# A change to a kernel

A Trainium2 kernel in raw Bass. Each change is traced through the code before it is run; then its result is given, and at the end why.

## The inputs

From the reference program:

~~~python
D_MODEL = 1024
BATCH = 1
SEQ = 512
DEPTH = 2
N_A = DEPTH // 2
N_B = DEPTH - N_A
HEAD_DIM = 64
MEM_LEN = 256
N_MEM_HEADS = 4
MEM_WIDTH = N_MEM_HEADS * HEAD_DIM
MIX_WIDTH = D_MODEL - MEM_WIDTH
CONV_CH = MIX_WIDTH
CONV_WIDTH = 31
N_FOX_HEADS = MIX_WIDTH // HEAD_DIM
D_FF = 2816
FFN_CONV_WIDTH = 3
BLOCK_Q = 128
RMS_EPS = 1e-6
LN_EPS = 1e-5
GRID_W = 64
CHUNK = 128
Q_BLOCK = 128
D_A = D_MODEL // 2
H_A = 8
HD_A = D_A // H_A
D_B = D_MODEL // 2
H_B = D_B // HEAD_DIM
KV_HEADS = 2
Q_PER_KV = H_B // KV_HEADS
D_KV = KV_HEADS * HEAD_DIM
ROPE_AXIS_DIM = HEAD_DIM // 2
ROPE_THETA = 10000.0
EPS = 1e-6
SPLITS = (D_A, D_A, D_A, D_B, D_KV, D_KV, D_B)
D_IN = sum(SPLITS)
D_MIX = D_A + D_B
_drawn_inputs = setup_inputs
def setup_inputs(seed=0):
    out = dict(first_inputs(seed))
    for name, value in second_inputs(seed + 1).items():
        if name != "x":
            out[name + "_2"] = value
    return out
def setup_inputs(seed=0):
    import zlib
    import numpy as np
    out = dict(_drawn_inputs(seed))
    spreads = {}
    factors = {'ln_b': 2.724, 'g_mem': 6.029, 'ln_a_b_2': 3.948, 'q_norm_g_2': 8.0, 'k_norm_g_2': 8.0}
    for name, (base, spread) in spreads.items():
        noise = np.random.default_rng([zlib.crc32(name.encode()), seed]).standard_normal(out[name].shape)
        drawn = base * np.exp(spread * noise) if base else spread * noise
        out[name] = __import__('jax').numpy.asarray(drawn.astype(out[name].dtype))
    for name, factor in factors.items():
        out[name] = (out[name] * factor).astype(out[name].dtype)
    return out
~~~

## The kernel

This version passes the check below. Parts that the changes do not touch are left out, as marked.

~~~python
from contextlib import ExitStack
import concourse.bass as bass
from concourse import mybir
P = 128
T = 512
TM = 256
D = 1024
KT = D // P
HD = 64
MIX = 768
MT = MIX // P
CW = 31
# ... lines 13 to 21 left out
UNIT = KT * P
SLOTS = 4
LINE = 256
AHEAD = SLOTS - 1
# ... lines 26 to 38 left out
U_QM0 = U_MEM0 + 4
U_GLU = U_QM0 + 2
# ... lines 41 to 45 left out
QM_UNIT, Q_UNIT, F_UNIT = 0, 2, 2 + MT
K_UNIT = (9, 10, 12, 14, 16, 18)
V_UNIT = (11, 13, 15, 17, 19, 20)
B_UNITS = F_UNIT + 1 + 2 * MT
U_OUT1 = U_B + B_UNITS
U_UP1 = U_OUT1 + KT
U_DN1 = U_UP1 + UP_UNITS
U_IN2 = U_DN1 + DOWN_UNITS
# ... lines 54 to 60 stand in the diff
L2_UNITS = IN2_UNITS + KT
UNITS = U_IN2 + 2 * L2_UNITS
def accs_before(u):
    n = u
    for first in (U_DN0, U_DN1):
        inside = min(max(u - first, 0), DOWN_UNITS)
        n -= inside - inside // DOWN_PER_TILE
    return n
# ... lines 69 to 76 stand in the diff
                    ("qn0", 1), ("qn1", 1), ("kn0", 1), ("kn1", 1)):
        PARAMS[name] = at
# ... lines 79 to 84 stand in the diff
        self.sem, self.engine, self.n, self.at = sem, engine, 0, 0
    def did(self, ins):
        self.n += 1
        ins.then_inc(self.sem, 1)
        return ins
    def wait(self):
        self.engine.wait_ge(self.sem, self.at + self.n)
    def link(self, ins):
        self.did(ins)
        self.wait()
def two_blocks(nc, wstream, xT, memT, params, consts, rope, wsT, sbT, post_rows, out):
# ... lines 96 to 100 left out
    MUL, ADD, SUB = ALU.mult, ALU.add, ALU.subtract
    ctx = ExitStack()
    with ctx:
        start = (nc.sbuf_base + 31) // 32 * 32
        cursor = [start]
        def put(name, shape, dt, at=None):
# ... lines 107 to 110 left out
            where = cursor[0] if at is None else at
# ... lines 112 to 116 left out
        xs_hi = put("xs_hi", [P, KT, T], f32r)
        xs_lo = put("xs_lo", [P, KT, T], f32r)
        raw = [put(f"raw{s}", [P, UNIT], f32) for s in range(SLOTS)]
        w_hi = [put(f"w_hi{s}", [P, KT, P], f32r) for s in range(SLOTS)]
        w_lo = [put(f"w_lo{s}", [P, KT, P], f32r) for s in range(SLOTS)]
# ... lines 122 to 143 left out
        par = put("par", [P, N_PARAMS], f32)
        g_in = put("g_in", [P, KT], f32)
# ... lines 146 to 172 left out
        def col(name, k=0):
            return par[:, PARAMS[name] + k:PARAMS[name] + k + 1]
# ... lines 175 to 182 left out
        glu = take("glu", [P, MT, T + CW - 1])
# ... lines 184 to 188 left out
        mem_kv0 = take("mem_kv0", [P, 4, TM])
# ... lines 190 to 193 left out
        sqm_sum = take("sqm_sum", [P, TM])
        rstd_m = take("rstd_m", [P, TM])
        gate = [take(f"gate{i}", [P, T]) for i in range(2)]
# ... lines 197 to 226 left out
        banks = ctx.enter_context(nc.psum_tensor("banks", [P, 8, T], f32))
        two_banks = [banks[:, 2 * i:2 * i + 2, :] for i in range(4)]
        bank = [two_banks[i // 2][:, i % 2, :] for i in range(8)]
# ... lines 230 to 234 left out
        b_mix = bank[7]
# ... lines 236 to 242 left out
        def turned_head(k):
            return bank[2 + k % HEAD_BANKS][:, 0:HEAD]
# ... lines 245 to 247 left out
        b_first = bank[2:6]
        b_second = [bank[6], bank[7], bank[0], bank[1]]
        g_post = qk[:, 0:2, :]
        def x_tokens(q, c):
            return x[:, QT * c:QT * c + QT, q * P:(q + 1) * P]
        def w_rows(w, slot, half):
            return w[slot][:].rearrange("p k c -> p (k c)")[:, half * T:(half + 1) * T]
# ... lines 255 to 260 stand in the diff
        first_summed = sem("first_summed")
        ln_rows_up = sem("ln_rows_up")
        ln_rows_down = sem("ln_rows_down")
        x_in = [sem(f"x_in{i}") for i in range(4)]
        mem_in = [sem("mem_in0"), sem("mem_in1")]
        l2_in = sem("l2_in")
        unit_in = [sem(f"unit_in{s}") for s in range(SLOTS)]
        unit_hi = sem("unit_hi")
        unit_lo = sem("unit_lo")
        unit_used = sem("unit_used")
        acc_free = sem("acc_free")
        consts_b = sem("consts_b")
        g_in_ok = sem("g_in_ok")
        split_hi = sem("split_hi")
# ... lines 275 to 280 left out
        cast_down = sem("cast_down")
        x_new = sem("x_new")
        sum_up = sem("sum_up")
        dve_did = sem("dve_did")
# ... lines 285 to 298 left out
        vt_up = sem("vt_up")
# ... lines 300 to 331 left out
        xs_free = sem("xs_free")
# ... lines 333 to 343 left out
        def attention(name, heads, causal, q_of, k_of, v_of, pt, keys, gates, tile0, read, banks=tight):
# ... lines 345 to 359 left out
        def mem_attention(name, qm, kv, vm, pt, read, banks=tight):
# ... lines 361 to 365 left out
        (SP_A, SP_YA, SP_F0, SP_Q, SP_KV, SP_YF, SP_F1, SP_C0, SP_YC0, SP_C1, SP_C1_LAST, SP_YC1) = range(12)
        XF_A, XF_O0, XF_Q, XF_KV, XF_O1, XF_C = range(6)
        att_m0 = mem_attention("m0", qm0, mem_kv0, vm0, [pt0], lambda p: (o_down, p + 1), spaced)
# ... lines 369 to 408 left out
            count += tiles if name not in ("mem", "x", "ln") else 0
# ... lines 410 to 413 left out
        cast_no = {}
        count = 0
        for name in STATS:
            cast_no[name] = count
            count += 5 if name[:2] == "qk" else 1
        QK_ORDER = (4, 0, 1, 2, 3)
        def cast_bank(name, nth=0):
            if name[:2] == "qk":
                return bank[6 - nth % 2]
            return b_mix if name in ("ln0", "ln1") else bank[5] if name == "pre0" else bank[6]
        def x_parts(l, q, c):
            return 2 * QT * l + 2 * q + c + 1
        VT_M0, VT_M1, VT_F, VT_C0, VT_C1, VT_END = 0, 2, 4, 4 + MT, 5 + MT, 6 + MT
# ... lines 427 to 444 stand in the diff
            for u in range(groups * SLOTS, UNITS):
                sp.wait_ge(unit_lo, u - SLOTS + 1)
                sp.dma_start(raw[u % SLOTS][:], wstream[u]).then_inc(unit_in[u % SLOTS], 16)
            for q in range(QT):
                for c in range(2):
                    sp.wait_ge(x_new, x_parts(1, q, c))
                    sp.dma_start(out[:, q, c], o_sb(2 * q + c)).then_inc(out_done, 16)
            sp.wait_ge(out_done, 16 * KT)
        @block.gpsimd
        def _(pool):
            def low(s, u):
                pool.wait_ge(unit_hi, u + 1)
                nc.gpsimd.tensor_tensor(w_lo[s][:].rearrange("p k c -> p (k c)"), raw[s][:],
                                        w_hi[s][:].rearrange("p k c -> p (k c)").bitcast(f32),
                                        SUB).then_inc(unit_lo, 1)
# ... lines 460 to 470 left out
            def lows(first, end):
                n = (end - first) // SLOTS
                if n >= 2:
                    with pool.Fori(0, n) as g:
                        for j in range(SLOTS):
                            low((first + j) % SLOTS, g * SLOTS + first + j)
                    first += n * SLOTS
                for u in range(first, end):
                    low(u % SLOTS, u)
            def diagonals(t):
                if t >= 2:
                    pool.wait_ge(part_up, NQ * (t - 1))
                n, w0 = PE_TAPS[t], PARAMS["w_dw_a"] + t * CW + DVE_TAPS[t]
# ... lines 484 to 496 stand in the diff
                    for i in a_steps(j, k):
                        if i < att_m0.n:
                            scale_block(att_m0, i)
                if 6 <= j < 10:
                    diagonals(j - 4)
            lows(U_MEM1 + AHEAD, U_B + AHEAD)
            for j in range(B_UNITS):
                low((U_B + j + AHEAD) % SLOTS, U_B + j + AHEAD)
# ... lines 505 to 507 left out
            lows(U_OUT1 + AHEAD, U_IN2 + ATT_FIRST + AHEAD)
# ... lines 509 to 517 left out
        def _(act):
            A = nc.scalar.activation
            own = Tally(act_did, act)
            def high(u, g=0):
                s = u % SLOTS
                if u >= SLOTS:
                    act.wait_ge(unit_used, g * SLOTS + (u - SLOTS + 1))
                act.wait_ge(unit_in[s], g * 16 + (u // SLOTS + 1) * 16)
                A(w_hi[s][:].rearrange("p k c -> p (k c)"), raw[s][:], ACT.Copy).then_inc(unit_hi, 1)
# ... lines 527 to 530 left out
            def split(no, gain, source, ready=None):
                for k in range(KT):
# ... lines 533 to 535 left out
                    A(xs_hi[:, k, :], source(k), ACT.Copy, **kw).then_inc(split_hi, 1)
# ... lines 537 to 577 left out
            def odd_down(a, i):
# ... lines 579 to 583 left out
                A(pt_of(a, p)[1][:, 0:nt, qt * P:(qt + 1) * P], a.t[1][:, 0:nt * P].rearrange("p (k q) -> p k q", q=P),
                  ACT.Copy).then_inc(at_pt_odd, 1)
            def out_high(a):
                def hook(p):
                    act.wait_ge(at_o, 2 * (a.p0 + p) + 2)
                    A(xs_hi[:, a.tile0 + p, :], a.o[(a.p0 + p) % len(a.o)][:], ACT.Copy).then_inc(split_hi, 1)
                return hook
            def values_down(no, dst, src_bank):
                act.wait_ge(vt_up, no + 1)
                A(dst, src_bank, ACT.Copy).then_inc(vt_down, 1)
            def ffn(l, up, dn, name):
# ... lines 595 to 597 left out
                with act.Fori(0, FT // 2) as g:
                    for j in range(2):
# ... lines 600 to 604 left out
                        for e, (src, dst) in enumerate(((u_g, t_g), (u_v, t_v))):
                            act.wait_ge(acc_free, g * 4 + (acc0 + 2 * j + e + 1))
# ... lines 607 to 609 left out
                            A(dst[:], src[:, 2:T + 2], ACT.Identity, scale=par[:, bass.ds(ch * 3 + (w0 + 2), 1)],
                              bias=par[:, bass.ds(ch + b0, 1)]).then_inc(tap0, 1)
# ... lines 612 to 614 left out
                        A(hid_hi[:, pair, :], t_g[:], ACT.Copy).then_inc(h_hi, 1)
                for m in range(KT):
                    for c in range(DOWN_PER_TILE):
                        high_for(dn + m * DOWN_PER_TILE + c)
                    act.wait_ge(acc_free, accs_before(dn) + m + 1)
                    if l == 0:
                        square(name, m, x[:, m, :])
                        A(xs_hi[:, m, :], x[:, m, :], ACT.Copy, scale=col("g_mix1", m)).then_inc(split_hi, 1)
                    else:
# ... lines 624 to 658 stand in the diff
                for i in range(NQ):
                    act.wait_ge(part_up, NQ * t + i + 1)
                    A(part[i][:], b_part[i][:], ACT.Copy).then_inc(part_down, 1)
            def gate_sigmoid(t):
                act.wait_ge(acc_free, U_GLU + 2 * t + 2)
# ... lines 664 to 671 stand in the diff
                    parts_down(j - 7)
                for k in range(KT):
                    for i in a_steps(j, k):
                        if i < att_m0.n:
                            exponentials(att_m0, i)
                        if 1 <= i <= att_m0.n:
                            odd_down(att_m0, i - 1)
            gate_sigmoid(MT - 1)
            high_for(U_MEM1)
            for p in range(2):
                tile_free(XF_A, U_MEM1 - 1, p)
                act.wait_ge(o_down, p + 1)
                A(xs_hi[:, p, :], qm0[:, p, :], ACT.Copy).then_inc(split_hi, 1)
# ... lines 685 to 688 left out
            A(chan_sum[:], bank[2][:], ACT.Copy).then_inc(ln_rows_down, 1)
            for t in range(MT):
                act.wait_ge(s_cent, t + 1)
                A(glu[:, t, 0:T], conv[:, t, :], ACT.Square).then_inc(ln_squared, 1)
# ... lines 693 to 695 left out
            A(rstd_ln[:], bank[4][:], ACT.Copy).then_inc(ln_rows_down, 1)
            high_for(U_OUT0)
            for t in range(MT):
                act.wait_ge(s_norm, t + 1)
                own.link(A(conv[:, t, :], conv[:, t, :], ACT.Silu, scale=col("ln_g", t), bias=col("ln_b", t)))
                if t == 0:
                    act.wait_ge(unit_used, U_MEM1)
                A(xs_hi[:, 2 + t, :], conv[:, t, :], ACT.Copy).then_inc(split_hi, 1)
            residual(U_OUT0, "f0", "g_ffn0", XF_O0)
            ffn(0, U_UP0, U_DN0, "b")
            def kv_high(k):
                tile_free(XF_Q, U_B + F_UNIT - 1, k)
                A(xs_hi[:, k, :], x[:, k, :], ACT.Copy, scale=col("g_kv", k)).then_inc(split_hi, 1)
            def y_high(k):
                tile_free(XF_KV, U_B + B_UNITS - 1, k)
                act.wait_ge(o_down, 2 + k + 1)
                src = qm1[:, k, :] if k < 2 else qf[:, k - 2, :]
                A(xs_hi[:, k, :], src, ACT.Copy).then_inc(split_hi, 1)
            def y_high_late(p):
                act.wait_ge(at_o, 2 * (att_f.p0 + p) + 2)
                tile_free(XF_KV, U_B + B_UNITS - 1, 2 + p)
                A(xs_hi[:, 2 + p, :], att_f.o[0][:], ACT.Copy).then_inc(split_hi, 1)
            for j in range(B_UNITS):
# ... lines 719 to 722 left out
                if j == F_UNIT + 1:
                    act.wait_ge(acc_free, accs_before(U_B) + F_UNIT + 1)
# ... lines 725 to 753 left out
            for l in range(2):
# ... lines 755 to 760 left out
                if l == 1:
                    squares_of_x(2)
                    for k in range(KT):
# ... lines 764 to 766 left out
                        A(xs_hi[:, k, HEAD:T], turned_last(k), ACT.Copy,
                          scale=col("pre_g1", k)).then_inc(split_hi, 1)
                    squares_of_x(3)
                a = att_g[l]
                no = (SP_YC0, SP_YC1)[l]
# ... lines 772 to 795 left out
                for j in range(3, IN2_UNITS):
# ... lines 797 to 834 left out
                    for t in range(3) if j == 3 else (j - 1,) if j <= 5 else ():
                        A(sq_qk[:, t, :], qk[:, t, :], ACT.Square).then_inc(q_sq, 1)
                        A(qk[:, t, :], qk[:, t, :], ACT.Copy,
                          scale=col(f"qn{l}" if t < 4 else f"kn{l}")).then_inc(q_gain, 1)
# ... lines 839 to 877 left out
                if l == 0:
                    for k in range(KT):
                        act.wait_ge(turned, QT - 1 + max(k - HEAD_BANKS + 1, 0))
                        A(xs_hi[:, k, 0:HEAD], turned_head(k), ACT.Copy,
                          scale=col("pre_g1", k)).then_inc(split_hi, 1)
# ... lines 883 to 885 left out
        def _(dve):
            V = nc.vector
            own = Tally(dve_did, dve)
# ... lines 889 to 891 left out
            def scaled(dst, u, width=T, by=None, factor=None, bank=None):
                src = take_acc(u, accs_before(u))
                if bank is not None:
                    src = bank
                by = rstd if by is None else by
                p = dst.shape[0]
                if factor is None:
                    V.tensor_tensor(dst, src[0:p, 0:width], by[0:p, 0:width], MUL).then_inc(acc_free, 1)
                else:
                    V.scalar_tensor_tensor(out=dst, in0=src[0:p, 0:width], scalar=factor, in1=by[0:p, 0:width],
                                           op0=MUL, op1=MUL).then_inc(acc_free, 1)
# ... lines 903 to 908 left out
            def add_square(name, k):
                base = norm_at[name][1]
                dve.wait_ge(squared, base + k + 1)
                src = (sq_va if name in ("ln0", "ln1") else sq)[(base + k) % 2][:]
# ... lines 913 to 920 left out
            def invert(name):
                n = stat_no[name]
                if name[:2] == "qk":
                    w, channels, eps = 40, HD, EPS_2
                else:
                    w = QT
                    _, _, channels, eps = NORMS[norm_at[name][0]]
                if name == "mem":
                    w = 2
                if name == "fin":
                    w = 2 * QT
                if name == "pre1":
                    dve.wait_ge(x_ss_ok, QT)
                else:
                    dve.wait_ge(stat_up, up_no[name] + 1)
                if n:
                    dve.wait_ge(cast_up, cast_no[name])
                m, t = (b_mix[:, TM + 64 * i:TM + 64 * i + w] for i in range(2))
                r = small[:, 0:w]
                sums = b_mix[:, 0:w] if name != "pre1" else x_ss[:]
                if name == "ln":
                    channels *= Q
                own.link(V.tensor_scalar(m, sums, 1.0 / channels, eps, MUL, ADD))
                if name == "fin":
                    own.link(V.tensor_scalar(r[:, 0:QT], m[:, 0:QT], EPS_2, None, MUL))
                    own.link(V.scalar_tensor_tensor(out=m[:, QT:w], in0=sums[:, QT:w], scalar=1.0 / channels,
                                                    in1=r[:, 0:QT], op0=MUL, op1=ADD))
                own.link(V.tensor_scalar(t.bitcast(i32), m.bitcast(i32), 1, None, ALU.arith_shift_right))
                own.link(V.tensor_scalar(r.bitcast(i32), t.bitcast(i32), -1.0, ROOT_BITS, MUL, ADD))
                for step in range(3):
                    own.link(V.tensor_tensor(t, m, r, MUL))
                    own.link(V.scalar_tensor_tensor(out=t, in0=t, scalar=-0.5, in1=r, op0=MUL, op1=MUL))
                    ins = V.scalar_tensor_tensor(out=r, in0=t, scalar=1.5, in1=r, op0=ADD, op1=MUL)
                    if step < 2:
                        own.link(ins)
                ins.then_inc(stat_inv, 1)
# ... lines 957 to 960 left out
            def low(no, gain, k):
                dve.wait_ge(split_hi, KT * no + k + 1)
                V.scalar_tensor_tensor(out=xs_lo[:, k, :], in0=x[:, k, :], scalar=col(gain, k),
                                       in1=xs_hi[:, k, :].bitcast(f32), op0=MUL, op1=SUB).then_inc(split_lo, 1)
            def residual(first, name, no, gain):
                for m in range(KT):
# ... lines 967 to 970 left out
                    src = take_acc(u, accs_before(u))
                    if u in (U_OUT0, U_OUT0 + 1):
                        src = bank[2 + m]
# ... lines 974 to 1022 left out
            def ffn(l, up, dn, name):
# ... lines 1024 to 1029 left out
                def pair_down(g, j, banks):
                    pair = g * 2 + j
                    n = g * 2 + (pairs0 + j)
                    for e, dst in enumerate((u_g, u_v)):
                        dve.wait_ge(unit_used, g * 4 + (up + 2 * j + e + 1))
                        V.tensor_tensor(dst[:, 2:T + 2], banks[e], rstd[:], MUL).then_inc(acc_free, 1)
# ... lines 1036 to 1049 left out
                    V.tensor_tensor(hid_lo[:, pair, :], t_g[:], hid_hi[:, pair, :].bitcast(f32),
                                    SUB).then_inc(h_lo, 1)
# ... lines 1052 to 1057 left out
                for m in range(KT):
                    dve.wait_ge(unit_used, dn + (m + 1) * DOWN_PER_TILE)
                    V.tensor_tensor(x[:, m, :], x[:, m, :], acc[(accs_before(dn) + m) % 2][:],
                                    ADD).then_inc(acc_free, 1)
# ... lines 1062 to 1064 left out
                    else:
                        add_square(name, 2 * m)
                        add_square(name, 2 * m + 1)
                        dve.wait_ge(split_hi, KT * SP_C0 + m + 1)
                        V.scalar_tensor_tensor(out=xs_lo[:, m, :], in0=x[:, m, :], scalar=g_in[:, m:m + 1],
                                               in1=xs_hi[:, m, :].bitcast(f32), op0=MUL, op1=SUB).then_inc(split_lo, 1)
            def layer_norm(name, base, src, n, total=b_vt[1], copies=1):
                dve.wait_ge(sum_up, base[0] + 1)
                for t in range(n):
                    V.scalar_tensor_tensor(out=src[:, t, :], in0=total[:], scalar=-1.0 / (n * P * copies), in1=src[:, t, :],
                                           op0=MUL, op1=ADD).then_inc(s_cent, 1)
            def partial_sum(dst, src, n):
                own.link(V.tensor_tensor(dst[:], src[:, 0, :], src[:, 1, :], ADD))
                for t in range(2, n):
                    if t < n - 1:
# ... lines 1080 to 1115 stand in the diff
                V.scalar_tensor_tensor(out=conv[:, t, :], in0=b_fold[:], scalar=col("b_dw_a", t), in1=conv[:, t, :],
                                       op0=ADD, op1=ADD).then_inc(conv_down, 1)
            def glu_product(t):
                dve.wait_ge(gate_ok, t + 1)
                V.scalar_tensor_tensor(out=glu[:, t, CW - 1:], in0=glu[:, t, CW - 1:], scalar=col("b_glu", t),
                                       in1=gate[t % 2][:], op0=ADD, op1=MUL).then_inc(glu_ok, 1)
                dve.wait_ge(glu_ok, t + 1)
            def conv_taps(t, first, end):
                even = {0: bank[7], 1: bank[7], 3: bank[2], 4: bank[2]}.get(t, chain[0])
                for tap in range(first, min(end, DVE_TAPS[t])):
# ... lines 1126 to 1129 left out
                    else:
                        dve.wait_ge(dve_did, own.n - 1)
                        own.did(V.scalar_tensor_tensor(out=c, in0=window, scalar=weight, in1=c, op0=MUL, op1=ADD))
                    if tap == DVE_TAPS[t] - 1:
                        own.wait()
                        own.link(V.tensor_tensor(conv[:, t, :], even[:], chain[1][:], ADD))
            def mem_out_down(p):
                dve.wait_ge(at_o, 2 * p + 2)
                V.tensor_copy(qm0[:, p, :], att_m0.o[0][:]).then_inc(o_down, 1)
            for j in range(2 * MT):
                t = j // 2 - 1
                if j >= 2 and j % 2 == 0:
                    own.wait()
                    glu_product(t)
                for k in range(KT):
                    at = KT * (j % 2) + k
                    for i in a_steps(j, k):
                        if i < att_m0.n:
                            maxima(att_m0, i)
                        if 1 <= i <= att_m0.n:
                            even_down(att_m0, i - 1)
                        if i < att_m0.n:
                            inverses(att_m0, i)
                        p = pair_ended(i)
                        if p is not None:
                            mem_out_down(p)
                    if t >= 0:
# ... lines 1157 to 1163 stand in the diff
            conv_finish(MT - 2)
            conv_finish(MT - 1)
            layer_norm("ln", (0,), conv, MT, bank[2], Q)
            for p in range(2):
                dve.wait_ge(split_hi, KT * SP_YA + p + 1)
                V.tensor_tensor(xs_lo[:, p, :], qm0[:, p, :], xs_hi[:, p, :].bitcast(f32), SUB).then_inc(split_lo, 1)
            for j in range(4):
                mem_down(mem_kv1, j, U_MEM1, acc[j // 2])
            invert("ln")
            spread("ln", rstd)
            for t in range(MT + 2):
                if t < MT:
                    V.tensor_tensor(conv[:, t, :], conv[:, t, :], rstd[:], MUL).then_inc(s_norm, 1)
                if t >= 2:
                    dve.wait_ge(split_hi, KT * SP_YA + t + 1)
                    V.tensor_tensor(xs_lo[:, t, :], conv[:, t - 2, :], xs_hi[:, t, :].bitcast(f32),
                                    SUB).then_inc(split_lo, 1)
# ... lines 1181 to 1186 left out
            def kv_low(k):
                dve.wait_ge(split_hi, KT * SP_KV + k + 1)
                V.scalar_tensor_tensor(out=xs_lo[:, k, :], in0=x[:, k, :], scalar=col("g_kv", k),
                                       in1=xs_hi[:, k, :].bitcast(f32), op0=MUL, op1=SUB).then_inc(split_lo, 1)
            def gate_sums():
                dve.wait_ge(f_act, 3)
                own.link(V.tensor_scalar(fl[2][:], fl[0][:], col("b_f"), 0.0, ADD, ALU.min))
# ... lines 1194 to 1197 left out
                for low in (slice(P // 4, P // 2), slice(3 * P // 4, P)):
                    V.tensor_tensor(gates[low, :], fl[3][low, :], gates[low, :].bitcast(f32), SUB).then_inc(f_done, 1)
# ... lines 1200 to 1203 left out
            def y_low(k):
                dve.wait_ge(split_hi, KT * SP_YF + k + 1)
                src = qm1[:, k, :] if k < 2 else qf[:, k - 2, :] if k < KT - 2 else att_f.o[0][:]
                V.tensor_tensor(xs_lo[:, k, :], src, xs_hi[:, k, :].bitcast(f32), SUB).then_inc(split_lo, 1)
# ... lines 1208 to 1250 left out
            def final_norm():
                dve.wait_ge(cast_up, cast_no["pre0"] + 1)
                for k in range(KT):
                    ins = V.scalar_tensor_tensor(out=x[:, k, :], in0=x[:, k, :], scalar=col("g_final", k),
                                                 in1=cast_bank("pre0")[:], op0=MUL, op1=MUL)
                ins.then_inc(cast_down, 1)
            for l in range(2):
# ... lines 1258 to 1264 left out
                no = (SP_YC0, SP_YC1)[l]
# ... lines 1266 to 1404 left out
        def _(pe):
# ... lines 1406 to 1410 left out
            def unit(u, a, hi=xs_hi, lo=xs_lo, width=T, first=None, hook=None, g=0, first_sem=None, lead=0,
                     before=(), freed=None, wait_acc=True,
                     dst=None):
                slot = u % SLOTS
                pe.wait_ge(unit_lo, g * SLOTS + (u + 1))
                if a >= 2 and wait_acc:
                    pe.wait_ge(acc_free, g * SLOTS + (a - 1))
                for k in range(KT):
                    for at, step in before:
                        if at == k:
                            step()
                    if first is not None:
                        pe.wait_ge(split_lo if first_sem is None else first_sem, first + min(k + lead, KT - 1) + 1)
                    last = products((acc[a % 2] if dst is None else dst)[:, 0:width], slot, k, hi[:, k, :], lo[:, k, :], k == 0, k == KT - 1)
                    if freed is not None and k < KT - 1:
                        last.then_inc(freed, 1)
                    if hook is not None and k in hook:
                        hook[k]()
                last.then_inc(unit_used, 1)
# ... lines 1430 to 1486 left out
            def part_unit(u, dst, first, columns, end, before=()):
# ... lines 1488 to 1494 left out
                if end:
                    last.then_inc(unit_used, 1)
            def enter_second(u, a):
# ... lines 1498 to 1500 left out
                for e in range(2):
                    pe.wait_ge(unit_lo, u + e + 1)
                    pe.wait_ge(acc_free, a - 1 + e)
# ... lines 1504 to 1507 left out
                pe.wait_ge(unit_lo, u + 3)
# ... lines 1509 to 1513 left out
            def enter_first(u, a):
                unit(u, a, first=KT * SP_C0, hook={KT - 1: lambda: stat("fin")})
                unit(u + 1, a + 1, hook={KT - 1: lambda: cast("fin", at=QT)})
                unit(u + 2, a + 2, hook={3: lambda: cast("pre0")}, wait_acc=False, dst=b_s[2])
            def stat(name, src=sq_sum, tiles=QT):
                if name in ("mem", "x"):
                    pe.wait_ge(first_summed, 1 if name == "mem" else 2)
                else:
                    _, base = norm_at[name]
                    count = NORMS[norm_at[name][0]][1]
                    pe.wait_ge(sq_added, base + count)
                n = stat_no[name]
                if n:
                    pe.wait_ge(stat_inv, n)
                for q in range(tiles):
                    last = MM(b_mix[:, q:q + 1], src[:, q * P:(q + 1) * P], ones[:, 0:1], start=True, stop=True)
                if name == "fin":
                    for q in range(tiles):
                        last = MM(b_mix[:, QT + q:QT + q + 1], sq_sum_fin[:, q * P:(q + 1) * P], ones[:, 0:1],
                                  start=True, stop=True)
                last.then_inc(stat_up, 1)
            def cast(name, tiles=QT, at=0):
                c = cast_no[name]
                pe.wait_ge(stat_inv, stat_no[name] + 1)
                if c:
                    pe.wait_ge(cast_down, c)
                for q in range(tiles):
                    last = nc.tensor.transpose(cast_bank(name)[:, q * P:(q + 1) * P],
# ... lines 1542 to 1550 stand in the diff
            def scores(a, i):
                b = a.i0 + i
                p, qt = i // QT, i % QT
                nk = keys_of(a, qt)
                if b >= len(a.s):
                    pe.wait_ge(at_exp, 2 * (b + 1 - len(a.s)))
# ... lines 1557 to 1578 left out
            def output(a, p):
                n = a.p0 + p
                pe.wait_ge(at_pt_even, a.i0 + QT * (p + 1))
                pe.wait_ge(at_pt_odd, a.i0 + QT * (p + 1))
                n1 = n - len(a.o)
                if n1 >= 0:
                    b = [c for c in attentions if c.p0 <= n1][-1]
                    s, v = b.read(n1 - b.p0)
                    pe.wait_ge(s, v)
                nt = a.keys // P
                for k in range(nt):
                    q0 = k * P if a.causal else 0
                    for e in range(2):
                        last = MM(a.o[n % len(a.o)][half(e), q0:T], a.v_of(2 * p + e, k), pt_of(a, p)[e][:, k, q0:T],
                                  start=(k == 0), stop=(k == nt - 1))
                        if k == nt - 1:
                            last.then_inc(at_o, 1)
# ... lines 1596 to 1605 left out
            def ffn(l, up, dn, name, no):
# ... lines 1607 to 1615 left out
                with pe.Fori(0, 2) as g:
                    for m in range(4):
                        pe.wait_ge(acc_free, g * 4 + (a0 + m - 1))
                        for c in range(DOWN_PER_TILE):
# ... lines 1620 to 1622 left out
                            pe.wait_ge(unit_lo, g * (4 * DOWN_PER_TILE) + (u + 1))
# ... lines 1624 to 1628 left out
                            last.then_inc(unit_used, 1)
# ... lines 1630 to 1650 left out
            def mem_unit(u, dst, first=None, before=()):
                pe.wait_ge(unit_lo, u + 1)
                for k in range(KT):
# ... lines 1654 to 1658 left out
                    last = products(dst, u % SLOTS, k, mem_hi[:, k, :], mem_lo[:, k, :], k == 0, k == KT - 1)
                last.then_inc(unit_used, 1)
            def half_bank(b, j):
                return b[:, j % 2 * TM:j % 2 * TM + TM]
            def a_step(i):
                if i < att_m0.n:
                    if i == 0:
                        pe.wait_ge(acc_free, U_GLU)
# ... lines 1667 to 1674 stand in the diff
                for t in tiles:
                    rows = slice(Q * (t % NQ), Q * (t % NQ) + Q)
                    last = MM(dst[rows, :], ones[:, 0:Q], src(t), start=t < NQ, stop=t + NQ >= MT)
                return last
            def ln_sums(first, end):
                pe.wait_ge(conv_down, end)
                return ln_rows(bank[2], lambda t: conv[:, t, :], range(first, end))
            def ln_total():
                pe.wait_ge(ln_rows_down, 1)
                MM(bank[2][:], ones, chan_sum[:], start=True, stop=True).then_inc(sum_up, 1)
# ... lines 1685 to 1687 left out
            def ln_stat():
                pe.wait_ge(ln_rows_down, 2)
                pe.wait_ge(stat_inv, stat_no["ln"])
                for q in range(QT):
                    last = MM(b_mix[:, q:q + 1], rstd_ln[:, q * P:(q + 1) * P], ones[:, 0:1], start=True, stop=True)
                last.then_inc(stat_up, 1)
            OUT0_BANK = (bank[2], bank[3], acc[0], acc[1])
            def out0_part(m, first, end):
                u = U_OUT0 + m
                if first == 0:
                    pe.wait_ge(unit_lo, u + 1)
                for k in range(first, end):
                    pe.wait_ge(split_lo, KT * SP_YA + k + 1)
# ... lines 1701 to 1723 stand in the diff
                    pe.wait_ge(at_pt_even, att_m0.n)
                    pe.wait_ge(at_pt_odd, att_m0.n)
                    pe.wait_ge(o_down, 2)
                if 6 <= j < 11:
                    conv_parts(j - 6)
            pe.wait_ge(acc_free, U_MEM1)
            mem_unit(U_MEM1, half_bank(acc[0], 0))
            conv_parts(MT - 1)
            ln_sums(0, MT - 1)
            mem_unit(U_MEM1 + 1, half_bank(acc[0], 1))
# ... lines 1734 to 1741 left out
            pe.wait_ge(acc_free, U_OUT0)
# ... lines 1743 to 1750 left out
            def b_step(i):
                if i < B_BLOCKS:
                    a, n = b_block(i)
                    if a is att_m1 and n == 0:
                        pe.wait_ge(acc_free, accs_before(U_B) + Q_UNIT)
# ... lines 1756 to 1758 left out
                    if a is att_f and n % QT == 0:
                        pe.wait_ge(acc_free, accs_before(U_B) + K_UNIT[n // QT] + 1)
# ... lines 1761 to 1766 left out
            def b_output(a, p):
                pe.wait_ge(vt_down, VT_M1 + 2 if a is att_m1 else VT_F + p + 1)
                output(a, p)
            def fox_values(t):
                pe.wait_ge(acc_free, accs_before(U_B) + V_UNIT[t] + 1)
                values_up(VT_F + t, vst[t % 2], QT)
            for j in range(B_UNITS):
                before = [(k, lambda i=i: b_step(i)) for k in range(KT) for i in b_steps(j, k)]
                if j - 1 in V_UNIT[:MT - 1]:
                    before.append((3, lambda: fox_values(V_UNIT.index(j - 1))))
                unit(U_B + j, accs_before(U_B) + j,
                     first=KT * SP_Q if j == 0 else KT * SP_KV if j == F_UNIT else None,
                     hook={3: lambda: stat("b")} if j == 0 else {3: lambda: cast("b")} if j == 1 else None,
                     before=before, freed=xs_free if j in (F_UNIT - 1, B_UNITS - 1) else None)
# ... lines 1781 to 1788 left out
            for l in range(2):
# ... lines 1790 to 1810 left out
                HEADS_AT = {
# ... lines 1812 to 1877 left out
                for j in range(3, IN2_UNITS):
                    before = [(k, lambda i=i: attention_step(i)) for k, i in steps_in(j)] + HEADS_AT.get(j, [])
# ... lines 1880 to 1975 left out
    put("b_f", np.tile(np.concatenate([a["b_f"], np.zeros(P // 4 - N_FOX, np.float32)]), 4))
# ... lines 1977 to 2026 left out
~~~

## The check

Each version is built for the chip and then run in the instruction-level simulator with its race detector on. The run must end, and the outputs must be finite and agree with the reference within bounds. A version can fail by a data race, a semaphore race, a deadlock, NaN or inf, wrong values, a read of memory that it has not written, or a refusal by the build. The simulator fills memory that was never written with NaN and refuses most reads of bytes that still belong to an earlier tile.

## Change 1, to the kernel above

~~~diff
--- before.py
+++ after.py
@@ -54,7 +54,7 @@
 IN2_UNITS = DFF // P
 ATT_FIRST = 9
 STEP = 6
-A_AT = [divmod(12 + 43 * i // 9, KT) for i in range(10)]
+A_AT = [divmod(16 + 39 * i // 9, KT) for i in range(10)]
 B_AT = [(3 + i, 4) for i in range(8)]
 B_AT += [divmod(11 * KT + 40 * p // 3 + q, KT) for p in range(MT) for q in (0, 3, 6, 10)]
 B_LATE = 7
@@ -69,8 +69,8 @@
 PARAMS = {}
 def _place_params():
     at = 0
-    for name, n in (("g_mix0", KT), ("g_mix1", KT), ("b_glu", 2 * MT), ("w_dw_a", MT * CW), ("b_dw_a", MT),
-                    ("ln_g", MT), ("ln_b", MT), ("g_kv", KT), ("b_f", 1), ("g_mem", KT), ("g_ffn0", KT),
+    for name, n in (("g_mem", KT), ("g_mix0", KT), ("g_mix1", KT), ("b_glu", 2 * MT), ("w_dw_a", MT * CW),
+                    ("b_dw_a", MT), ("ln_g", MT), ("ln_b", MT), ("g_kv", KT), ("b_f", 1), ("g_ffn0", KT),
                     ("g_ffn1", KT), ("w_dw_f0", 2 * FT * 3), ("w_dw_f1", 2 * FT * 3), ("b_dw_f0", 2 * FT),
                     ("b_dw_f1", 2 * FT), ("g_final", KT), ("pre_g0", KT), ("pre_g1", KT), ("post_g0", KT),
                     ("post_g1", KT), ("lna_g0", AT), ("lna_g1", AT), ("lna_b0", AT), ("lna_b1", AT),
@@ -79,6 +79,7 @@
         at += n
     return at
 N_PARAMS = _place_params()
+FIRST_PARAMS = 2 * KT
 N_CONSTS = 4 * P + 2 + N_FOX + Q
 class Tally:
     def __init__(self, sem, engine):
@@ -255,6 +256,7 @@
         def sem(name):
             return ctx.enter_context(nc.semaphore(name))
         consts_in = sem("consts_in")
+        gains_in = sem("gains_in")
         params_in = sem("params_in")
         ln_squared = sem("ln_squared")
         first_squared = sem("first_squared")
@@ -427,18 +429,30 @@
         block = ctx.enter_context(nc.Block())
         @block.sync
         def _(sp):
-            sp.dma_start(raw[0][:], wstream[0]).then_inc(unit_in[0], 16)
-            sp.dma_start(par[:], params).then_inc(params_in, 16)
+            def weights(u):
+                if u >= SLOTS:
+                    sp.wait_ge(unit_lo, u - SLOTS + 1)
+                sp.dma_start(raw[u % SLOTS][:], wstream[u]).then_inc(unit_in[u % SLOTS], 16)
+            def x_tiles(i):
+                sp.dma_start(x[:, 2 * i:2 * i + 2, :], xT[:, 2 * i:2 * i + 2, :]).then_inc(x_in[i], 16)
+            weights(0)
+            sp.dma_start(par[:, 0:FIRST_PARAMS], params[:, 0:FIRST_PARAMS]).then_inc(gains_in, 16)
             for i in range(2):
                 sp.dma_start(memx[:, 4 * i:4 * i + 4, :], memT[:, 4 * i:4 * i + 4, :]).then_inc(mem_in[i], 16)
-            sp.dma_start(raw[1][:], wstream[1]).then_inc(unit_in[1], 16)
+            weights(1)
+            weights(2)
+            x_tiles(0)
+            weights(3)
+            x_tiles(1)
+            weights(4)
+            x_tiles(2)
+            x_tiles(3)
+            sp.dma_start(par[:, FIRST_PARAMS:], params[:, FIRST_PARAMS:]).then_inc(params_in, 16)
             sp.dma_start(cst[:], consts).then_inc(consts_in, 16)
-            for i in range(4):
-                sp.dma_start(x[:, 2 * i:2 * i + 2, :], xT[:, 2 * i:2 * i + 2, :]).then_inc(x_in[i], 16)
-                if i < 2:
-                    sp.dma_start(raw[2 + i][:], wstream[2 + i]).then_inc(unit_in[2 + i], 16)
+            for u in range(SLOTS + 1, 2 * SLOTS):
+                weights(u)
             groups = UNITS // SLOTS
-            with sp.Fori(1, groups) as g:
+            with sp.Fori(2, groups) as g:
                 for s in range(SLOTS):
                     sp.wait_ge(unit_lo, g * SLOTS + s - SLOTS + 1)
                     sp.dma_start(raw[s][:], wstream[g * SLOTS + s]).then_inc(unit_in[s], 16)
@@ -484,13 +498,17 @@
                 nc.gpsimd.tensor_tensor(diag[t % 2][:, 0:n, :], fold.unsqueeze(1).to_broadcast([P, n, Q]),
                                         par[:, w0:w0 + n].unsqueeze(2).to_broadcast([P, n, Q]),
                                         MUL).then_inc(diag_ok, 1)
-            for u in range(U_GLU + AHEAD):
-                low(u % SLOTS, u)
-                if u == 4:
-                    pool.wait_ge(params_in, 16)
-                    pool.wait_ge(consts_in, 16)
-                if u in (4, 5):
-                    diagonals(u - 4)
+            low(0, 0)
+            pool.wait_ge(unit_lo, 3)
+            low(3, 3)
+            low(0, 4)
+            pool.wait_ge(unit_lo, 6)
+            low(2, 6)
+            pool.wait_ge(params_in, 16)
+            pool.wait_ge(consts_in, 16)
+            for t in range(2):
+                diagonals(t)
+                low((7 + t) % SLOTS, 7 + t)
             for j in range(2 * MT):
                 low((U_GLU + j + AHEAD) % SLOTS, U_GLU + j + AHEAD)
                 for k in range(KT):
@@ -624,35 +642,41 @@
                         square(name, 2 * m, x[:, m, :])
                         square(name, 2 * m + 1, x[:, m, :], scale=col("g_final", m))
                         A(xs_hi[:, m, :], x[:, m, :], ACT.Copy, scale=g_in[:, m:m + 1]).then_inc(split_hi, 1)
+            def x_high(k):
+                if k % 2 == 0:
+                    act.wait_ge(x_in[k // 2], 16)
+                A(xs_hi[:, k, :], x[:, k, :], ACT.Copy, scale=col("g_mix0", k)).then_inc(split_hi, 1)
             high(0)
-            act.wait_ge(params_in, 16)
+            act.wait_ge(gains_in, 16)
             for k in range(KT):
                 if k % 4 == 0:
                     act.wait_ge(mem_in[k // 4], 16)
                 A(mem_hi[:, k, :], memx[:, k, :], ACT.Copy, scale=col("g_mem", k)).then_inc(memsplit_hi, 1)
-                if k == 3:
-                    high(1)
+            high(1)
             high(2)
             for k in range(KT):
                 A(mem_sq[:, k, :], memx[:, k, :], ACT.Square).then_inc(first_squared, 1)
+                if k == 3:
+                    high(3)
             for k in range(KT):
-                if k % 2 == 0:
-                    act.wait_ge(x_in[k // 2], 16)
-                A(xs_hi[:, k, :], x[:, k, :], ACT.Copy, scale=col("g_mix0", k)).then_inc(split_hi, 1)
+                x_high(k)
+                if k == 1:
+                    high(4)
+            high(5)
+            for k in range(KT):
                 A(x_sq[:, k, :], x[:, k, :], ACT.Square).then_inc(first_squared, 1)
-                if k == 1:
-                    high(3)
-            high(4)
-            high(5)
+            high(6)
+            act.wait_ge(params_in, 16)
             act.wait_ge(consts_in, 16)
             A(ident_b[:], ident, ACT.Copy).then_inc(consts_b, 1)
             A(mask_b[:], mask, ACT.Copy).then_inc(consts_b, 1)
             A(sel[:], gate_of, ACT.Copy).then_inc(consts_b, 1)
-            for u in range(6, U_GLU + AHEAD):
+            for u in range(7, U_GLU + AHEAD):
                 high(u)
             def mem_values_down(t):
+                act.wait_ge(vt_up, VT_M0 + 2)
                 values_down(VT_M0 + t, vm0[:, :, t * P:(t + 1) * P],
-                            b_mix[:, 0:TM].rearrange("p (k c) -> p k c", c=P))
+                            bank[5][:, t * TM:t * TM + TM].rearrange("p (k c) -> p k c", c=P))
             def parts_down(t):
                 if t:
                     act.wait_ge(fold_up, NQ * t)
@@ -664,8 +688,9 @@
                 A(gate[t % 2][:], gate[t % 2][:], ACT.Sigmoid, bias=col("b_glu", MT + t)).then_inc(gate_ok, 1)
             for j in range(2 * MT):
                 high_for(U_GLU + j)
-                if j < 2:
-                    mem_values_down(j)
+                if j == 1:
+                    for t in range(2):
+                        mem_values_down(t)
                 if j >= 2 and j % 2 == 0:
                     gate_sigmoid(j // 2 - 1)
                 if 7 <= j < 12:
@@ -1080,36 +1105,45 @@
                         own.link(V.tensor_tensor(dst[:], dst[:], src[:, t, :], ADD))
                     else:
                         V.tensor_tensor(dst[:], dst[:], src[:, t, :], ADD).then_inc(s_sum, 1)
-            dve.wait_ge(params_in, 16)
-            V.tensor_tensor(g_in[:], par[:, PARAMS["g_final"]:PARAMS["g_final"] + KT],
-                            par[:, PARAMS["pre_g0"]:PARAMS["pre_g0"] + KT], MUL).then_inc(g_in_ok, 1)
+            def weight_low(u):
+                dve.wait_ge(unit_hi, u + 1)
+                dve.wait_ge(unit_lo, u)
+                V.tensor_tensor(w_lo[u % SLOTS][:].rearrange("p k c -> p (k c)"), raw[u % SLOTS][:],
+                                w_hi[u % SLOTS][:].rearrange("p k c -> p (k c)").bitcast(f32),
+                                SUB).then_inc(unit_lo, 1)
+            def mem_down(dst, j, first, src):
+                dve.wait_ge(unit_used, first + j // 2 * 2 + 2)
+                V.tensor_tensor(dst[:, j, :], src[:, j % 2 * TM:j % 2 * TM + TM], rstd_m[:], MUL).then_inc(acc_free, 1)
+            dve.wait_ge(gains_in, 16)
             for k in range(KT):
                 dve.wait_ge(memsplit_hi, k + 1)
                 V.scalar_tensor_tensor(out=mem_lo[:, k, :], in0=memx[:, k, :], scalar=col("g_mem", k),
                                        in1=mem_hi[:, k, :].bitcast(f32), op0=MUL, op1=SUB).then_inc(memsplit_lo, 1)
+            weight_low(1)
+            weight_low(2)
             dve.wait_ge(first_squared, KT)
             V.tensor_reduce(sqm_sum[:], mem_sq[:].rearrange("p k t -> p t k"), AX.X, ADD).then_inc(first_summed, 1)
             for k in range(KT):
                 dve.wait_ge(split_hi, KT * SP_A + k + 1)
                 V.scalar_tensor_tensor(out=xs_lo[:, k, :], in0=x[:, k, :], scalar=col("g_mix0", k),
                                        in1=xs_hi[:, k, :].bitcast(f32), op0=MUL, op1=SUB).then_inc(split_lo, 1)
-                if k == 5:
-                    invert("mem")
+            weight_low(5)
+            invert("mem")
             dve.wait_ge(first_squared, 2 * KT)
             V.tensor_reduce(sq_sum[:], x_sq[:].rearrange("p k t -> p t k"), AX.X, ADD).then_inc(first_summed, 1)
             spread("mem", rstd_m, TM)
-            def mem_down(dst, j, first, src):
-                dve.wait_ge(unit_used, first + j // 2 * 2 + 2)
-                V.tensor_tensor(dst[:, j, :], src[:, j % 2 * TM:j % 2 * TM + TM], rstd_m[:], MUL).then_inc(acc_free, 1)
             for j in range(4):
                 mem_down(mem_kv0, j, U_MEM0, bank[4 + j // 2])
-            dve.wait_ge(first_summed, 2)
-            for t in range(MT):
-                own.did(V.memset(glu[:, t, 0:CW - 1], 0.0))
             invert("x")
             spread("x", rstd)
             for j in range(2):
                 scaled(qm0[:, j, :], U_QM0 + j, factor=HD ** -0.5, bank=bank[2 + j])
+            dve.wait_ge(params_in, 16)
+            V.tensor_tensor(g_in[:], par[:, PARAMS["g_final"]:PARAMS["g_final"] + KT],
+                            par[:, PARAMS["pre_g0"]:PARAMS["pre_g0"] + KT], MUL).then_inc(g_in_ok, 1)
+            dve.wait_ge(first_summed, 2)
+            for t in range(MT):
+                own.did(V.memset(glu[:, t, 0:CW - 1], 0.0))
             def conv_finish(t):
                 dve.wait_ge(fold_up, NQ * (t + 1))
                 own.wait()
@@ -1157,7 +1191,8 @@
                         conv_taps(t, at, at + 1)
                 if 8 <= j < 12:
                     conv_finish(j - 8)
-                scaled(glu[:, j // 2, CW - 1:] if j % 2 == 0 else gate[j // 2 % 2][:], U_GLU + j)
+                scaled(glu[:, j // 2, CW - 1:] if j % 2 == 0 else gate[j // 2 % 2][:], U_GLU + j,
+                       bank=bank[6] if j == 2 else None)
             glu_product(MT - 1)
             own.wait()
             conv_taps(MT - 1, 0, DVE_TAPS[MT - 1])
@@ -1542,9 +1577,9 @@
                                                small[:, at + q:at + q + 1].to_broadcast([P, P]), ident)
                 last.then_inc(cast_up, 1)
             def values_up(no, src, parts):
-                if no:
+                if no >= VT_M1:
                     pe.wait_ge(vt_down, no)
-                b = bank[4] if no >= VT_C0 else b_mix
+                b = bank[4] if no >= VT_C0 else half_bank(bank[5], no) if no < VT_M1 else b_mix
                 for q in range(parts):
                     last = nc.tensor.transpose(b[:, q * P:(q + 1) * P], src[:, q * P:(q + 1) * P], ident)
                 last.then_inc(vt_up, 1)
@@ -1667,8 +1702,9 @@
                     scores(att_m0, i)
                 p = pair_ended(i)
                 if p is not None:
+                    output(att_m0, p)
+                if i == 1:
                     pe.wait_ge(vt_down, VT_M0 + 2)
-                    output(att_m0, p)
                 if 1 <= i <= att_m0.n:
                     transposes(att_m0, i - 1)
             def ln_rows(dst, src, tiles):
@@ -1701,23 +1737,28 @@
                     last = products(OUT0_BANK[m][:], u % SLOTS, k, xs_hi[:, k, :], xs_lo[:, k, :], k == 0, k == KT - 1)
                 if end == KT:
                     last.then_inc(unit_used, 1)
+            def mem_values_up(t):
+                pe.wait_ge(acc_free, U_QM0)
+                values_up(VT_M0 + t, mem_kv0[:, 2 + t, :], 2)
+            def first_stat(name, *where):
+                pe.wait_ge(consts_in, 16)
+                stat(name, *where)
             for j in range(4):
                 mem_unit(U_MEM0 + j, half_bank(bank[4 + j // 2], j), first=0 if j == 0 else None)
-                if j == 2:
-                    pe.wait_ge(consts_in, 16)
-                    stat("mem", sqm_sum, 2)
-                if j == 3:
-                    cast("mem", 2)
-            unit(U_QM0, U_QM0, first=KT * SP_A, wait_acc=False, dst=bank[2])
-            unit(U_QM0 + 1, U_QM0 + 1, before=[(2, lambda: stat("x"))], wait_acc=False, dst=bank[3])
+            unit(U_QM0, U_QM0, first=KT * SP_A, before=[(1, lambda: first_stat("mem", sqm_sum, 2))], wait_acc=False,
+                 dst=bank[2])
+            unit(U_QM0 + 1, U_QM0 + 1, before=[(5, lambda: cast("mem", 2))], wait_acc=False, dst=bank[3])
             for j in range(2 * MT):
                 before = [(k, lambda i=i: a_step(i)) for k in range(KT) for i in a_steps(j, k)]
                 if j == 0:
-                    before.append((4, lambda: cast("x")))
-                unit(U_GLU + j, U_GLU + j, before=before, freed=xs_free if j == 2 * MT - 1 else None, wait_acc=j >= 2)
-                if j < 2:
-                    pe.wait_ge(acc_free, U_QM0)
-                    values_up(VT_M0 + j, mem_kv0[:, 2 + j, :], 2)
+                    before.append((7, lambda: stat("x")))
+                if j == 1:
+                    before += [(2 + t, lambda t=t: mem_values_up(t)) for t in range(2)]
+                    before.append((5, lambda: cast("x")))
+                if j == 2:
+                    pe.wait_ge(cast_down, cast_no["x"] + 1)
+                unit(U_GLU + j, U_GLU + j, before=before, freed=xs_free if j == 2 * MT - 1 else None, wait_acc=j >= 3,
+                     dst=bank[6] if j == 2 else None)
                 if 7 <= j < 12:
                     conv_fold(j - 7)
                 if j == 6:
~~~

### Trace

1. Inventory in diff order.
   - A_AT changes from 12+43i//9 to 16+39i//9.
   - Host parameter order puts g_mem and g_mix0 first. FIRST_PARAMS=16, with new semaphore gains_in.
   - SP loads are reordered. Units 4..7 are peeled and the Fori starts at 2.
   - Pool no longer makes lows 1, 2 and 5. DVE makes them with `weight_low`, so unit_lo gets two producers.
   - ACT start is reordered. mem values now come from halves of bank[5].
   - DVE start is reordered. g_in and the glu memsets move later. GLU unit j=2 is read from bank[6].
   - PE: values_up writes bank[5], vt_down is waited for at i==1, stat/cast of mem and x move later, and j=2 goes to bank[6].

   Numbers: U_MEM0=0 (taken from the opening loads and `range(U_GLU + AHEAD)`), U_QM0=4, U_GLU=6.

2. Parameters. Is any column read before its DMA? g_mem occupies 0..7 and g_mix0 8..15, exactly 16. ACT waits gains_in before `col("g_mem")` and x_high uses only g_mix0. DVE waits gains_in before mem_lo. g_final, pre_g0 and b_glu are read after `dve.wait_ge(params_in, 16)` or ACT's own params_in wait. Pool waits params_in before diagonals. g_mem is removed from its old place, so there is no duplicate. The host packing is mostly left out; its visible `put("b_f", ...)` goes by name.

3. unit_lo with two producers. Can one value be met by different increments?
   - Pool low 0 gives 1.
   - weight_low(1) waits 1 and gives 2; weight_low(2) waits 2 and gives 3.
   - Pool waits 3, then low 3 gives 4 and low 4 gives 5.
   - weight_low(5) waits 5 and gives 6.
   - Pool waits 6; lows 6, 7, 8 give 7, 8, 9. The loop continues with low 9.

   Every handover has a wait, so the value n always means units 0..n-1. No semaphore race.

4. Raw and weight slots. weights(4) waits unit_lo 1, weights(5) 2, weights(6) 3, weights(7) 4. Fori g=2, s=0 is unit 8 and waits 2*4-4+1=5. Each low follows its high through unit_hi, so raw is free of both readers. w_lo[1] is rewritten by weight_low(5) after unit_hi 6. high(5) waited unit_used 2, so PE is done with unit 1. The unit_in counts stay at 16 per use, and `(u // SLOTS + 1) * 16` matches.

5. Startup deadlock hunt.
   - ACT: high(0), mem_hi, high(1), high(2), four squares, high(3), four squares, x_high 0..1, high(4) [unit_used 1], x_high 2..7, high(5) [2], x squares, high(6) [3], high(7) [4], high(8) [5].
   - PE unit 0 needs memsplit_lo 8 and unit_lo 1. Units 1 and 2 need DVE's two weight_lows, which follow mem_lo. Unit 3 needs pool low 3.
   - Unit 4 needs unit_lo 5 and split_lo 1. At k=1 its stat waits consts_in and first_summed 1, which DVE did before xs_lo.
   - DVE's weight_low(5) needs high(5), which needs only unit 1. DVE then inverts mem on stat_up 1.
   - Unit 5 needs unit_lo 6, already given before invert. At k=5 its cast needs stat_inv 1.

   SP's block at weights(4) needs only pool low 0. params and consts are issued after it, before weights(5). No cycle.

6. Second half of the start. DVE reduces x squares (first_summed 2), spreads mem, and runs mem_down 0..3 (acc_free 4). invert("x") waits for stat x in unit 6 at k=7, which needs first_summed 2 and stat_inv 1: both given. The cast is in unit 7 at k=5 and needs stat_inv 2 and cast_down 1. spread x and the qm0 scalings bring acc_free to 6. mem_values_up at k=2,3 needs acc_free 4. ACT at j=1 first runs its high (unit 10, by the AHEAD pattern; high_for is left out), waiting unit_used 7. PE finishes unit 6 without ACT's help there. Then vt_up 2 comes from unit 7. This advances.

7. bank[5]. Could PE write it while ACT or DVE reads? mem_down's last read gives acc_free 4, and PE waits for that. ACT waits `VT_M0 + 2` = 2 before either half, so both transposes are complete. Without the old vt_down wait the halves are disjoint: half_bank(…,0) is 0..255 and half_bank(…,1) is 256..511, matching ACT's `t*TM`. The [P,2,P] view fits vm0's slice. Next use: at i==1 PE waits vt_down 2 before transposes(0). Every later output is behind it too, so vm0 is written before it is read.

8. b_mix. stat mem is its first writer. stat x waits stat_inv 1, posted by invert's last instruction, which reads t there. DVE's bank[7] chain for t=0 starts at j=2, after invert("x") has read the sums. Closed by DVE's stat_up wait.

9. bank[6] for j=2. Cast x lies there. PE waits `cast_down, cast_no["x"] + 1` = 2 before unit 8, so the spread has read it. DVE's scaled for j=2 takes bank[6] and gives acc_free 9. j=3 has a=9 and waits 8, which is the read of j=1 from acc[1]. j=4 has a=10 and waits 9. Both parities hold.

10. Does attention use bank[6] during j=2? A_AT now gives (2,0), (2,4), (3,0), (3,5), (4,1), (4,5), (5,2), (5,6), (6,2), (6,7). The `spaced` banks are left out. An output for pair 0 cannot precede block 3's scores at (3,5) and the transposes after them, in a_step(4) at (4,1). Unit j=4 has by then waited acc_free 9, so an output bank equal to bank[6] is ordered. A score or transpose bank equal to bank[6] would race, but no printed line says so. Likewise scores(1) precedes the vt_down wait, which matters only if a score bank is bank[5]. The wait on acc_free 6 (qm0's banks 2 and 3) before scores(0) suggests banks 2 and 3 for the scores.

11. Attention timing on the other engines. ACT, DVE and pool use the same a_steps. At j=2 gate_sigmoid(0) needs acc_free 8, given by DVE's j=0 and j=1 before its j=2 steps. DVE's glu_product(0) then gets gate_ok 1. Maxima 0 needs scores 0, issued by PE at (2,0) with acc_free 6 met. The last step stays at (6,7), before the j==6 waits.

12. Moved memsets and overlays. The glu pads are still behind first_summed 2. qm0 is now written before that explicit wait, but invert("x") waits stat_up 2, and PE posted that only after first_summed 2. The pads are counted in own and `own.wait()` at j=2 precedes the first taps. g_in is still announced through g_in_ok.

13. Weighing. No printed fault is found. The riskiest new access is the bank[6] write for j=2, closed by the cast_down wait before it and by j=4's acc_free 9 after it. The remaining doubt is the unseen attention bank list. The forecast is a pass.

Verdict before the run: it passes the check (chance of passing: 82 in 100).

### Result

The version passed the check. It also gave the right result on a Trainium2 chip.

## Why change 1 passed

A near version failed with a data race:

~~~text
PsumBankConflict: PSUM bank conflict (core 0): DVE WRITE(banks) and the earlier PE WRITE(banks) both use PSUM bank 7, partitions 0-31, and nothing orders them: the earlier instruction is PE instruction #216 and engine DVE is only synchronized with PE instructions through #208.
Prior Instruction I-5441 :  PE Matmult out=[dt.float32@banks_set+3712:[[4096, 128], [1, 128]]] in=[dt.float32@cst_82_set:[[558, 128], [1, 128]], dt.float32@mem_kv0_103_set+896:[[1024, 128], [1, 128]]] start_tensor_calc=True stop_tensor_calc=True is_transpose=True tile_size=(128, 128) tile_position=(0, 0)  update:S[vt_up]++1
[cut]
~~~

From that version to this one (the hunks that bear on the fault; 3 others are left out):

~~~diff
--- before.py
+++ after.py
@@ -675,6 +675,7 @@
                 high(u)
             def mem_values_down(t):
+                act.wait_ge(vt_up, VT_M0 + 2)
                 values_down(VT_M0 + t, vm0[:, :, t * P:(t + 1) * P],
-                            b_mix[:, 0:TM].rearrange("p (k c) -> p k c", c=P))
+                            bank[5][:, t * TM:t * TM + TM].rearrange("p (k c) -> p k c", c=P))
             def parts_down(t):
                 if t:
@@ -1578,7 +1578,7 @@
                 last.then_inc(cast_up, 1)
             def values_up(no, src, parts):
-                if no:
+                if no >= VT_M1:
                     pe.wait_ge(vt_down, no)
-                b = bank[4] if no >= VT_C0 else b_mix
+                b = bank[4] if no >= VT_C0 else half_bank(bank[5], no) if no < VT_M1 else b_mix
                 for q in range(parts):
                     last = nc.tensor.transpose(b[:, q * P:(q + 1) * P], src[:, q * P:(q + 1) * P], ident)
@@ -1737,4 +1738,7 @@
                 if end == KT:
                     last.then_inc(unit_used, 1)
+            def mem_values_up(t):
+                pe.wait_ge(acc_free, U_QM0)
+                values_up(VT_M0 + t, mem_kv0[:, 2 + t, :], 2)
             def first_stat(name, *where):
                 pe.wait_ge(consts_in, 16)
@@ -1750,12 +1754,10 @@
                     before.append((7, lambda: stat("x")))
                 if j == 1:
+                    before += [(2 + t, lambda t=t: mem_values_up(t)) for t in range(2)]
                     before.append((5, lambda: cast("x")))
                 if j == 2:
                     pe.wait_ge(cast_down, cast_no["x"] + 1)
-                    before.append((2, lambda: values_up(VT_M0 + 1, mem_kv0[:, 3, :], 2)))
                 unit(U_GLU + j, U_GLU + j, before=before, freed=xs_free if j == 2 * MT - 1 else None, wait_acc=j >= 3,
                      dst=bank[6] if j == 2 else None)
-                if j == 1:
-                    values_up(VT_M0, mem_kv0[:, 2, :], 2)
                 if 7 <= j < 12:
                     conv_fold(j - 7)
~~~

The easiest place to break was bank 7, which is `b_mix`. DVE's tap chain for t=0 starts in its j=2 pass and writes there: `{0: bank[7], 1: bank[7], ...}`.

The near version's message names PE #216. Its `banks_set+3712` is 7·512+128, and `mem_kv0_103_set+896` is 3·256+128. So it is the q=1 transpose of `values_up(VT_M0 + 1, mem_kv0[:, 3, :], 2)`, which stood at k=2 of PE's j=2 unit. DVE had synchronized only through #208. The DVE instruction is not named; it is likely a tap of that chain, since no printed DVE line waits for `vt_up`.

Here `half_bank(bank[5], no) if no < VT_M1` takes both transposes out of bank 7. The last early PE write there is then `stat("x")`, and `invert("x")` waits for its `stat_up` before any tap.

In bank 5, `pe.wait_ge(acc_free, U_QM0)` covers DVE's reads. ACT's `act.wait_ge(vt_up, VT_M0 + 2)` keeps it from reading one half while PE writes the other. That wait is needed because two engines in one bank and quadrant collide even at different columns, as the Trainium skill's PSUM page states.

The message gives the missing order, and the code gives the cure. This version also ran correctly on the chip; no chip run of the near version is shown.

The trace in hindsight. The forecast was right. Steps 7 and 8 decided it: bank 5 is guarded by `acc_free` 4 and `vt_up` 2, and the chain in bank 7 is covered by DVE's `stat_up` wait. Step 8 did not spell out that moving the value transposes is what makes the `stat_up` wait sufficient, but step 7 had placed them in bank 5.

Step 10 rested on the left-out `spaced` banks, and step 6 on the left-out `high_for`. The simulator pass settles for this build that no score, transpose or output bank of the early attention conflicts with bank 5 or bank 6, and that the start does not deadlock.

To carry over. When PE transposes are moved later into a loop where DVE begins to use their PSUM bank as scratch, find the DVE wait that covers the last transpose. A wait for an earlier matmul in that bank does not cover it.
